# A change to a kernel

A Trainium2 kernel in raw Bass. Each change is traced through the code before it is run; then its result is given, and at the end why.

## The inputs

From the reference program:

~~~python
D_MODEL = 1024
BATCH = 1
SEQ = 512
DEPTH = 2
DEC_BATCH = 1
DEC_SEQ = 32
PAST_LEN = 512
CHUNK = 64
N_RET_HEADS = 4
RET_DK = 128
RET_DV = 256
RET_ROPE_THETA = 10000.0
N_DIFF_HEADS = 8
DIFF_HD = 64
DIFF_ROT = DIFF_HD // 4
ROPE_THETA = 500000.0
Q_BLOCK = 128
D_FF = 2816
CONV_W = 3
EPS = 1e-6
RET_QK = N_RET_HEADS * RET_DK
RET_V = N_RET_HEADS * RET_DV
DIFF_W = N_DIFF_HEADS * 2 * DIFF_HD
SPLITS = (RET_QK, RET_QK, RET_V, RET_V, DIFF_W, DIFF_W, DIFF_W, D_MODEL, D_MODEL)
IN_W = sum(SPLITS)
kernel_name = 'hybrid_retention_diffattn_streaming_step'
_drawn_inputs = setup_inputs
def setup_inputs(seed: int = 0) -> dict:
    key = jax.random.key(seed)
    ks = jax.random.split(key, 24)
    def nrm(k, shape, scale):
        return jax.random.normal(k, shape, jnp.float32) * scale
    return {
        'x_prompt': nrm(ks[0], (BATCH, SEQ, D_MODEL), 1.0),
        'x_sample': nrm(ks[1], (DEC_BATCH, DEC_SEQ, D_MODEL), 1.0),
        'cache_k': nrm(ks[2], (DEPTH, DEC_BATCH, PAST_LEN, N_DIFF_HEADS, 2 * DIFF_HD), 1.0),
        'cache_v': nrm(ks[3], (DEPTH, DEC_BATCH, PAST_LEN, N_DIFF_HEADS, 2 * DIFF_HD), 1.0),
        'state_ret': nrm(ks[4], (DEPTH, DEC_BATCH, N_RET_HEADS, RET_DK, RET_DV), 0.5),
        'state_conv': nrm(ks[5], (DEPTH, DEC_BATCH, CONV_W - 1, 2 * D_FF), 1.0),
        'norm1_g': 1.0 + nrm(ks[6], (DEPTH, D_MODEL), 0.05),
        'w_in': nrm(ks[7], (DEPTH, D_MODEL, IN_W), D_MODEL ** -0.5),
        'ret_norm_g': 1.0 + nrm(ks[8], (DEPTH, RET_DV), 0.05),
        'q_norm_g': 1.0 + nrm(ks[9], (DEPTH, DIFF_HD), 0.05),
        'k_norm_g': 1.0 + nrm(ks[10], (DEPTH, DIFF_HD), 0.05),
        'lambda_q1': nrm(ks[11], (DEPTH, DIFF_HD), 0.1),
        'lambda_k1': nrm(ks[12], (DEPTH, DIFF_HD), 0.1),
        'lambda_q2': nrm(ks[13], (DEPTH, DIFF_HD), 0.1),
        'lambda_k2': nrm(ks[14], (DEPTH, DIFF_HD), 0.1),
        'diff_norm_g': 1.0 + nrm(ks[15], (DEPTH, 2 * DIFF_HD), 0.05),
        'w_branch_a': nrm(ks[16], (DEPTH, RET_V, D_MODEL), RET_V ** -0.5),
        'w_branch_b': nrm(ks[17], (DEPTH, DIFF_W, D_MODEL), DIFF_W ** -0.5),
        'w_out': nrm(ks[18], (DEPTH, D_MODEL, D_MODEL), D_MODEL ** -0.5),
        'norm2_g': 1.0 + nrm(ks[19], (DEPTH, D_MODEL), 0.05),
        'w_up': nrm(ks[20], (DEPTH, D_MODEL, 2 * D_FF), D_MODEL ** -0.5),
        'conv_w': nrm(ks[21], (DEPTH, CONV_W, 2 * D_FF), CONV_W ** -0.5),
        'conv_b': nrm(ks[22], (DEPTH, 2 * D_FF), 0.02),
        'w_down': nrm(ks[23], (DEPTH, D_FF, D_MODEL), D_FF ** -0.5),
    }
def setup_inputs(seed=0):
    import zlib
    import numpy as np
    out = dict(_drawn_inputs(seed))
    spreads = {}
    factors = {'conv_b': 2.787}
    for name, (base, spread) in spreads.items():
        noise = np.random.default_rng([zlib.crc32(name.encode()), seed]).standard_normal(out[name].shape)
        drawn = base * np.exp(spread * noise) if base else spread * noise
        out[name] = __import__('jax').numpy.asarray(drawn.astype(out[name].dtype))
    for name, factor in factors.items():
        out[name] = (out[name] * factor).astype(out[name].dtype)
    return out
~~~

## The kernel

This version passes the check below. Parts that the changes do not touch are left out, as marked.

~~~python
from contextlib import ExitStack
import numpy as np
import concourse.bass as bass
from concourse import mybir
F32 = mybir.dt.float32
F32R = mybir.dt.float32r
ALU = mybir.AluOpType
ACT = mybir.ActivationFunctionType
AX = mybir.AxisListType.X
ds = bass.ds
P = 128
DEPTH = 2
D_MODEL = 1024
SEQ = 512
DEC = 32
PAST = 512
TOK = SEQ + DEC
HALF = TOK // 2
NT = SEQ // P
TILES = NT + 1
ROWS = [P] * NT + [DEC]
RET_HEADS, RET_DK, RET_DV = 4, 128, 256
DIFF_HEADS, DIFF_HD, DIFF_ROT = 8, 64, 16
HW = 2 * DIFF_HD
# ... lines 25 to 28 left out
UC = 256
# ... lines 30 to 62 left out
        np.eye(P, dtype=f), rc.reshape(P, -1), rs.reshape(P, -1), dc.reshape(P, -1), dsn.reshape(P, -1),
# ... lines 64 to 81 left out
class Stream:
    def __init__(self, eng, name, known, seen, handles):
        self.e, self.known, self.seen, self.handles = eng, known, seen, handles
        self.step = name + "_step"
        self.layer = self.index = None
        self.phase = "P"
# ... lines 88 to 94 left out
        self.layer, self.phase, self.index, self.here, self.waited = None, "end", None, {}, {}
# ... lines 96 to 111 left out
    def at(self, sem, key=None, k=None):
        if k is None:
            k = self.known.keys[(self.phase, sem, key)] if self.known else 1
        k = max(k, self.waited.get(sem, k))
        self.waited[sem] = k
        if self.known is None:
            return self.handles(sem), 1
        c = self.known
        if self.phase == "P":
            return self.handles(sem), k
        value = c.per.get("P", {}).get(sem, 0) + k
        if self.phase == "end":
            return self.handles(sem), value + DEPTH * c.layer(sem)
        value += c.start(self.phase).get(sem, 0)
        if c.layer(sem):
            value = self.layer * c.layer(sem) + value
        each = c.per.get(self.phase, {}).get(sem, 0)
        if self.index is not None and each:
            value = self.index * each + value
        return self.handles(sem), value
    def own(self):
        sem, k = self.last or (self.step, self.here.get(self.step, 0))
        return self.at(sem, k=k)
    def up(self, sem, key=None, n=1):
        self.here[sem] = self.here.get(sem, 0) + n
        if key is not None and self.first():
            assert (self.phase, sem, key) not in self.seen.keys, (self.phase, sem, key)
            self.seen.keys[(self.phase, sem, key)] = self.here[sem]
        if n == 1:
            self.last = (sem, self.here[sem])
        return self.handles(sem), n
# ... lines 143 to 145 left out
    def prime(self, sem, n):
        self.e.sem_inc(self.handles(sem), n)
        self.here[sem] = self.here.get(sem, 0) + n
def program(nc, A, known):
# ... lines 150 to 152 left out
    with ctx:
# ... lines 154 to 157 left out
        def sb(name, shape, dt=F32, stack=ctx):
            return stack.enter_context(nc.sbuf_tensor(name, shape, dt))
# ... lines 160 to 168 left out
        rs1 = sb("rs1", [P, TILES])
# ... lines 170 to 174 left out
        hl1 = sb("hl1", [P, KC, 2, TOK], F32R)
# ... lines 176 to 181 left out
        at = 0
# ... lines 183 to 186 left out
        ident = take(P)
# ... lines 188 to 205 left out
        ss = sb("ss", [P, 60])
        ms = sb("ms", [P, 60])
# ... lines 208 to 213 stand in the diff
        mix = ExitStack()
        mer = sb("mer", [P, KC, TOK], F32, mix)
        base = ExitStack()
        with ExitStack() as s:
            rawq = sb("rawq", [P, TILES, UC], F32, s)
        sT_hi = sb("sT_hi", [P, NT * UC], F32R, base)
        rk_sample = sb("rk_sample", [P, UC], F32, base)
        rk = rawq
        with ExitStack() as s:
# ... lines 223 to 226 left out
            vd = sb("vd", [P, TILES, UC], F32, s)
            rawk = sb("rawk", [P, TILES, UC], F32, s)
            prob = sb("prob", [P, 2, 1024], F32, s)
            aT = sb("aT", [P, 2, SEQ], F32, s)
            rt = sb("rt", [P, 2, TILES * 4 * 8], F32, s)
# ... lines 232 to 238 stand in the diff
        osum = rt[0:DEC, 0, 0:HW]
        with ExitStack() as s:
# ... lines 241 to 259 left out
        with ExitStack() as s:
            act = sb("act", [P, FB, 2, GP], F32R, s)
            up = sb("up", [P, 2, 2, GP + 2], F32, s)
            ca = sb("ca", [P, 2, GP], F32, s)
            th = sb("th", [P, GP], F32, s)
            af = sb("af", [P, GP], F32, s)
            cs = sb("cs", [P, 4, 2 * FB], F32, s)
            csT = sb("csT", [4 * 2 * FB, P], F32, s)
        ps = ctx.enter_context(nc.psum_tensor("ps", [P, 4096], F32))
# ... lines 269 to 275 stand in the diff
            return ("mm0", "mm1", "t")[(n + 2) % 3]
        def pv(bank, rows, n, off=0):
            return ps[0:rows, BANK[bank] + off:BANK[bank] + off + n]
        UNITS = dict(S=1, D=4, R=11, M=16, F=FB + KC, G=FB + KC)
        FIRST = dict(S=0, D=1, R=17, M=28, F=44, G=55)
        LEN = dict(S=[UNIT], D=[UNIT] * 4, R=[UNIT] * 11, M=[UNIT] * 16, F=[UNIT] * FB + [DU] * KC, G=[UNIT] * FB + [DU] * KC)
# ... lines 282 to 293 left out
        def slot(phase, j):
            return (j + (phase in ("D", "R", "G"))) % 2
# ... lines 296 to 301 left out
        def cache_load(S, e, l, i, hh, name):
            src = A[f"cache_{name}"][ds(l, 1), 0, :, ds(i * 2 + hh, 1), :].rearrange("a (c p) h d -> p (a c h) d", p=P)
            e.dma_start({"k": kc_n, "v": vc_n}[name][:, :, :], src).then_inc(*S.up(f"cache_{name}{hh}", "in", n=16))
        def kv_store(S, e, l, i, name, buf):
            dst = A[f"new_{name}_prompt"][ds(l, 1), 0, :, ds(i * 2, 2), :].rearrange("a (c p) h d -> p (a c) h d", p=P)
            e.dma_start(dst, buf[:, 0:NT, :].rearrange("p c (h d) -> p c h d", h=2)).then_inc(*S.up("kv_out", (name, 0), n=16))
            dst = A[f"new_{name}_sample"][ds(l, 1), 0, :, ds(i * 2, 2), :].rearrange("a s h d -> s a h d")
            e.dma_start(dst, buf[0:DEC, NT:TILES, :].rearrange("p c (h d) -> p c h d", h=2)).then_inc(
                *S.up("kv_out", (name, 4), n=16))
        def sync_program(S):
            e = S.e
            def load_unit(phase, j, what):
# ... lines 314 to 321 stand in the diff
                    e.wait_ge(*S.at("mm_ready", ("N", j - 2, NT)))
                if phase == "M" and j < 2:
                    e.wait_ge(*S.at("mm_ready", k=-NT - TILES * (1 - j)))
                n, src = what
                s = slot(phase, j)
                for a in (0, n // 2):
                    e.dma_start(raw[:, s, a:a + n // 2], src[:, a:a + n // 2]).then_inc(*S.up(f"raw{s}", n=16))
# ... lines 329 to 333 left out
            e.dma_start(prob[:, :, 0:4 * DIFF_HD], A["lambdas"]).then_inc(*S.up("lambdas", "in", n=16))
            for l in S.layers():
                for phase, _ in ORDER:
                    for i in S.bodies(phase):
# ... lines 338 to 343 left out
                        if phase == "D":
                            for j, what in enumerate(us):
                                load_unit(phase, j, what)
                                if j == 1:
                                    e.wait_ge(*S.at("o_ready", k=0))
                                    e.wait_ge(*S.at("t_ready", k=0))
                                    e.wait_ge(*S.at("pool_step", k=0))
                                    e.wait_ge(*S.at("act_free_o", k=0))
                                    cache_load(S, e, l, i, 0, "k")
                                    cache_load(S, e, l, i, 0, "v")
                            e.wait_ge(*S.at("dve_step", ("rope", "k")))
# ... lines 355 to 361 stand in the diff
                                load_unit(phase, j, what)
                                if j == 1:
# ... lines 364 to 368 left out
                                    e.wait_ge(*S.at("dve_free_o", k=0))
# ... lines 370 to 391 left out
        def pool_program(S):
# ... lines 393 to 401 left out
            def power(n, key, at=0, sem="dve_step"):
# ... lines 403 to 405 left out
            def norm_power(bank):
                e.wait_ge(*S.at(f"dve_free_{bank}", "mean"))
                e.tensor_tensor(rs1[:, :], ms5[:, :], mhalf[:, 0:TILES], ALU.pow).then_inc(*S.up("rs_ready", "rstd"))
            S.prime("w_ready", 4)
            S.prime("pool_step", 1)
            e.memset(mhalf[:, :], -0.5).then_inc(*S.up("pool_step"))
            e.memset(one[:, :], 1.0).then_inc(*S.up("pool_step", "one"))
            e.memset(sTs_x[:, :], 0.0).then_inc(*S.up("pool_step"))
            e.memset(qx[:, :], 0.0).then_inc(*S.up("pool_step"))
            for l in S.layers():
                for _ in S.bodies("S"):
                    lo("S", 1)
                    norm_power("mm1")
                    for s in ("act_step", "dve_step", "cs_out"):
                        e.wait_ge(*S.at(s, k=0))
# ... lines 421 to 427 stand in the diff
                    e.memset(qs[:, :, :], 0.0).then_inc(*S.up("pool_step"))
                for p in S.bodies("D"):
                    if p == 0:
                        lo("D", 1)
# ... lines 432 to 442 left out
                for _ in S.bodies("R"):
                    for j in range(1, UNITS["R"] + 1):
                        lo("R", j)
                        if j % 3 == 2:
                            h = j // 3
                            e.wait_ge(*S.at("dve_step", ("ms", "ret", h)))
                            e.tensor_tensor(rsr[:, :], msr[:, :], mhalf[:, 0:TILES], ALU.pow).then_inc(*S.up("pool_step", ("rstd", "ret", h)))
# ... lines 450 to 464 left out
        def pe_program(S):
            e = S.e
            free = {}
            def acquire(bank, act=0, dve=0):
                if bank not in free:
                    free[bank] = {"act": 0, "dve": 0, "last": ("act", "dve")}
                b = free[bank]
                for who in b["last"]:
                    e.wait_ge(*S.at(f"{who}_free_{bank}", k=b[who]))
                b["last"] = tuple(w for w, n in (("act", act), ("dve", dve)) if n)
                b["act"] += act
                b["dve"] += dve
# ... lines 477 to 482 left out
            def ready(ins, *keys):
                ins.then_inc(*S.up("mm_ready", keys[0]))
# ... lines 485 to 525 left out
            def sample_products(bank, s):
                for c in range(KC):
                    rows = slice(DEC * (c % 4), DEC * (c % 4 + 1))
                    ins = e.matmul(ps[rows, BANK[bank]:BANK[bank] + UC], xs[:, c, :], raw[:, s, c * UC:(c + 1) * UC],
                                   start=(c < 4), stop=(c >= 4))
                return ins
            def raw_here(j):
                e.wait_ge(*S.at(f"raw{slot(S.phase, j)}", k=32 * (j // 2 + 1)))
            def n_tile(j, m, X, act=0, dve=0, chunk=None, bank=None):
                bank = bank or mm_bank()
                acquire(bank, act, dve)
                if m < NT:
                    out = pv(bank, P, UC)
                    for c in range(KC):
# ... lines 540 to 543 left out
                        if chunk:
                            chunk(c, int(m > 1))
                        e.matmul(out, hi, wh, start=(c == 0), stop=False)
                        e.matmul(out, hi, wl, start=False, stop=False)
                        ins = e.matmul(out, lo, wh, start=False, stop=(c == KC - 1))
                    ready(ins, ("N", j, m), *([("end", j)] if m == NT - 1 else []))
# ... lines 550 to 557 stand in the diff
                        n_tile(j, m, X, act=1, dve=1, bank=banks[m])
                    else:
                        n_tile(j, m, X, act=int(not dve), dve=int(dve), chunk=chunk if m in (0, 2) else None, bank=banks[m])
                    if after:
                        after(m)
            def feature_transposes(src, bank, key, act, dve):
# ... lines 564 to 572 left out
            e.wait_ge(*S.at("pool_step", "one"))
            for _ in S.layers():
                for _ in S.bodies("S"):
# ... lines 576 to 590 left out
                    ready(sample_products(S_BANKS[NT], 0), ("N", 0, NT), ("end", 0))
                    stats("mm1")
                for p in S.bodies("D"):
                    start()
                    tile[0] = 1
# ... lines 596 to 602 stand in the diff
                        for c in range(NT):
                            ins = e.transpose(pv("t", P, P, c * P), kc_n[:, c, :], ident)
                        ins.then_inc(*S.up("t_ready", ("kc", hh)))
                    def queries(m):
                        if m == (3 if p == 0 else 1):
                            e.wait_ge(*S.at("tables", k=0))
# ... lines 609 to 615 stand in the diff
                            u = 2 if kind == "g" else 3
                            if kind == "s":
                                raw_here(u)
                            elif t == 0:
# ... lines 620 to 654 left out
                    def scores(n):
                        hh, ib = steps[n]
                        bank = f"s{n % 2}"
                        if ib < NT:
                            acquire(bank, act=1)
                            if n == 0:
                                e.wait_ge(*S.at("dve_free_s0", ("lo", "q", 0)))
                                e.wait_ge(*S.at("dve_free_s0", ("lo", "k", 0)))
                            if n == 5:
                                e.wait_ge(*S.at("dve_free_s1", ("lo", "k", 1)))
                            keys = max(ib + 1, 2) * P
                            for i, (a, b) in enumerate(((0, 0), (0, 1), (1, 0))):
                                for c in range(2):
                                    rows = slice(c * DIFF_HD, (c + 1) * DIFF_HD)
                                    ins = e.matmul(pv(bank, P, keys, c * 512), qdT[rows, hh, a, ib * P:(ib + 1) * P],
                                                   kdT[rows, hh, b, 0:keys], start=(i == 0), stop=(i == 2))
# ... lines 671 to 678 left out
                    def weighted(n):
                        hh, ib = steps[n]
                        e.wait_ge(*S.at("dve_step", ("a", n)))
                        if ib < NT:
                            acquire("t", act=1)
                            for jb in range(ib + 1):
                                ins = e.transpose(pv("t", P, P, jb * P), prob[:, n % 2, jb * P:(jb + 1) * P], ident)
                            ins.then_inc(*S.up("t_ready", ("a", n)))
# ... lines 687 to 694 stand in the diff
                        acquire("o", act=1, dve=int(ib == NT))
                        e.wait_ge(*S.at("act_free_t", ("aT", n)))
                        if ib < NT:
                            if n == 0:
                                e.wait_ge(*S.at("act_free_mm0", ("v", 3)))
                                e.wait_ge(*S.at("act_free_mm1", ("v", 2)))
                            for jb in range(ib + 1):
# ... lines 702 to 713 stand in the diff
                    scores(1)
                    for n in range(10):
# ... lines 716 to 728 left out
                for _ in S.bodies("R"):
                    start()
                    tile[0] = 0
                    for hh in range(RET_HEADS):
# ... lines 733 to 759 left out
                        def outs(ib):
# ... lines 761 to 763 left out
                            if hh == 0 and ib == 1:
                                e.wait_ge(*S.at("osum_done", "osum"))
# ... lines 766 to 808 left out
                for _ in S.bodies("M"):
# ... lines 810 to 834 left out
                    for u in range(4):
                        t_unit(4 + u, hl2, dve=1, before=lambda t, u=u: dif_chunk(2 * u + t // 2) if t % 2 else None,
                               chunk=ret_ready if u == 0 else None)
# ... lines 838 to 853 left out
                def feed_forward(phase):
                    start()
                    for j in range(FB):
                        for t in range(4):
                            t_tile(j, 1 - t // 2, t % 2, hl1, dve=1 + t % 2, bank=UP_BANKS[j % 2][t], last=(t == 3), first=(t == 0),
                                   chunk=half_ready if phase == "F" and j == 0 and t < 2 else None)
# ... lines 860 to 918 left out
        def act_program(S):
            e = S.e
            def hi(phase, j, part):
                n = prep_len(phase, j)
                s = slot(phase, j)
                if part == 0:
                    if phase != "P":
                        if j >= 2:
                            e.wait_ge(*S.at("mm_ready", ("end", j - 2)))
                        else:
                            e.wait_ge(*S.at("mm_ready", k=0))
# ... lines 930 to 934 left out
                e.activation(whi[:, s, a:b], raw[:, s, a:b], ACT.Copy).then_inc(*S.up("hi_ready", ("hi", j, part)))
# ... lines 936 to 948 stand in the diff
            def norm_square(c, part):
# ... lines 950 to 971 left out
            e.wait_ge(*S.at("pool_step", "one"))
# ... lines 973 to 981 left out
            for l in S.layers():
                for _ in S.bodies("S"):
# ... lines 984 to 988 left out
                    for m in range(NT):
                        e.wait_ge(*S.at("mm_ready", ("N", 0, m)))
                        e.activation(rawq[:, m, :], pv(S_BANKS[m], P, UC), ACT.Copy, scale=rs1[:, m:m + 1]).then_inc(
                            *S.up(f"act_free_{S_BANKS[m]}", ("q", m)))
                    rest_copy(S_BANKS[NT], ("N", 0, NT), None)
                for p in S.bodies("D"):
                    def square(buf, name):
                        e.wait_ge(*S.own())
                        e.activation(prob[:, :, :].rearrange("p a b -> p (a b)")[:, 0:TILES * UC],
                                     buf[:, :, :].rearrange("p a b -> p (a b)"), ACT.Square).then_inc(
                                         *S.up("act_step", key=("sq", name)))
                    def key_tile(m):
                        e.wait_ge(*S.at("mm_ready", ("N", 0, m)))
                        e.activation(rawk[:, m, :], pv(D_BANKS["k"][m], P, UC), ACT.Copy, scale=rs1[:, m:m + 1]).then_inc(
                            *S.up(f"act_free_{D_BANKS['k'][m]}", ("k", m)))
                    if p == 0:
                        e.wait_ge(*S.at("kv_out", k=0))
                        key_tile(0)
                        hi("D", 1, 0)
                        hi("D", 1, 1)
                    for s in ("dve_step", "dve_free_o", "kv_out", "o_ready", "t_ready", "dve_free_mm1", "dve_free_s1b",
                              "act_free_mm0", "act_free_mm1", "act_free_t", "act_free_o", "act_free_s0", "act_free_s1"):
# ... lines 1011 to 1016 stand in the diff
                            e.wait_ge(*S.at("qk_sum", ("ss", "q")))
                            square(rawk, "k")
                            hi("D", 2, 0)
                            hi("D", 2, 1)
                        for m in TILE_ORDER:
# ... lines 1022 to 1024 left out
                            if m == 0 and u == 0:
                                hi("D", 1, 0)
                                hi("D", 1, 1)
                            if u == 0 and m < NT:
                                key_tile(m)
                            elif m < NT:
# ... lines 1031 to 1039 stand in the diff
                                    e.wait_ge(*S.at("s_ready", ("q", hh)))
                                    for c in range(2):
                                        rows = slice(c * DIFF_HD, (c + 1) * DIFF_HD)
                                        bank = BANK[f"s{hh}"]
                                        e.activation(qs[rows, hh, c * DEC:(c + 1) * DEC], ps[rows, bank + SEQ:bank + TOK], ACT.Copy,
                                                     scale=DIFF_HD ** -0.5).then_inc(*S.up("act_step", key=("qs", hh, c)))
                                    e.activation(qdT[:, hh, 0, :], pv(f"s{hh}", P, SEQ), ACT.Copy,
                                                 scale=DIFF_HD ** -0.5).then_inc(*S.up(f"act_free_s{hh}", ("q", hh)))
                    def take_filled(n):
                        for kind, tt in filled_at(n):
# ... lines 1050 to 1052 left out
                            if kind == "g":
                                bank = f"mm{(tt + 1) % 2}"
                                e.wait_ge(*S.at("mm_ready", ("T", 2, tt // 2, tt % 2)))
                                e.wait_ge(*S.own())
                                e.activation(mer[:, ds(p * 2 + tt // 2, 1), (tt % 2) * HALF:(tt % 2 + 1) * HALF].rearrange("p a b -> p (a b)"),
                                             pv(bank, P, HALF), ACT.Copy).then_inc(*S.up(f"act_free_{bank}", ("ga", tt)))
# ... lines 1059 to 1061 left out
                            elif kind == "q":
                                bank = f"mm{tt % 2}"
                                e.wait_ge(*S.at("mm_ready", ("N", 3, tt)))
                                if tt == 0:
                                    e.wait_ge(*S.at("s_ready", ("q", 1)))
                                e.activation(rawq[:, tt, :], pv(bank, P, UC), ACT.Copy, scale=rs1[:, tt:tt + 1]).then_inc(
# ... lines 1068 to 1071 left out
                    def exps(n):
# ... lines 1073 to 1078 left out
                        if ib < NT:
                            k = (ib + 1) * P
                            for c in range(2):
                                src = pv(f"s{b}", P, k, c * 512)
# ... lines 1083 to 1092 left out
                    def turn(n):
# ... lines 1094 to 1098 left out
                        if ib < NT:
                            e.activation(aT[:, n % 2, 0:(ib + 1) * P], pv("t", P, (ib + 1) * P), ACT.Copy).then_inc(
                                *S.up("act_free_t", ("aT", n)))
                        else:
                            v = pv("t", P, TILES * 2 * DEC).rearrange("p (c n) -> p c n", c=TILES)
                            e.activation(aTs[:, 0:NT, :], v[:, 0:NT, :], ACT.Copy).then_inc(*S.up("act_free_t"))
                            e.activation(aTs[0:DEC, NT, :], v[0:DEC, NT, :], ACT.Copy).then_inc(
                                *S.up("act_free_t", ("aT", n)))
                    def out(n):
# ... lines 1108 to 1111 left out
                        if ib < NT:
                            e.activation(odif[0:r, ib, ds(p * 2 * HW + hh * HW, HW)], pv("o", r, HW), ACT.Copy, scale=rinv[0:r, n % 4, 0:1]).then_inc(
                                *S.up("act_free_o", key=("o", n)))
                        else:
                            e.activation(osum, ps[DEC:2 * DEC, BANK["o"]:BANK["o"] + HW], ACT.Copy).then_inc(*S.up("act_free_o", key=("o", n)))
                    take_filled(-1)
                    for hh in range(2):
                        e.wait_ge(*S.at("s_ready", ("k", hh)))
                        e.activation(kdT[:, hh, 0, :], pv(f"s{hh}", P, SEQ), ACT.Copy).then_inc(
# ... lines 1121 to 1144 left out
                for _ in S.bodies("R"):
                    prev = None
# ... lines 1147 to 1157 left out
                    for hh in range(RET_HEADS):
                        for u in range(3):
                            if hh == 0 and u == 0:
                                continue
                            for m in TILE_ORDER:
# ... lines 1163 to 1177 left out
                                if m < NT:
                                    e.wait_ge(*S.at("mm_ready", ("N", j, m)))
                                    if u == 2:
                                        e.wait_ge(*S.own())
                                        e.activation(oret[:, 2 * hh:2 * hh + 2, m, :], pv(bank, P, UC).rearrange("p (t d) -> p t d", t=2), ACT.Tanh,
                                                     scale=hr[:, m:m + 1]).then_inc(*S.up(f"act_free_{bank}", key))
# ... lines 1184 to 1190 left out
                                else:
                                    rest_copy(bank, ("N", j, m), prev, scaled=u < 2)
                                    prev = (f"dve_free_{bank}", ("rest", hh, u)) if u < 2 else ("dve_step", ("rest", hh, u))
                                    sample_bank = bank
                                if u == 2 and m == 1:
                                    e.wait_ge(*S.at(f"dve_free_{sample_bank}", ("gsum", hh)))
                                    e.wait_ge(*S.own())
                                    e.activation(oret[0:DEC, 2 * hh:2 * hh + 2, NT, :], rest[:, 0:UC].rearrange("p (t d) -> p t d", t=2), ACT.Tanh,
                                                 scale=hr[0:DEC, NT:TILES]).then_inc(
# ... lines 1200 to 1395 left out
        def dve_program(S):
            e = S.e
            def mean(n, width, key, at=0, sums=None, sem="dve_step"):
                e.wait_ge(*S.own())
                e.tensor_scalar(ms[:, at:at + n], ss[:, at:at + n] if sums is None else sums, 1.0 / width, EPS, ALU.mult, ALU.add).then_inc(
                    *S.up(sem, key=("ms", key)))
            def norm_mean(bank):
                e.wait_ge(*S.at("st_ready", "stats"))
                e.wait_ge(*S.own())
                e.tensor_scalar(ms5[:, 0:NT], pv(bank, P, NT), 1.0 / D_MODEL, EPS, ALU.mult, ALU.add).then_inc(
                    *S.up(f"dve_free_{bank}"))
                e.tensor_scalar(ms5[0:2 * DEC, NT:TILES], pv(bank, 2 * DEC, 1, NT), 1.0 / D_MODEL, EPS, ALU.mult, ALU.add).then_inc(
                    *S.up(f"dve_free_{bank}", "mean"))
            def spread_copy(bank, scale):
                e.wait_ge(*S.at("s_ready", "spread"))
                e.wait_ge(*S.own())
                e.tensor_scalar(spread_rstd[:, :], pv(bank, P, TOK), scale, None, ALU.mult).then_inc(
# ... lines 1413 to 1419 left out
            def norm_sum(c, part):
                e.wait_ge(*S.at("sq_ready", ("sq", c, part)))
                e.wait_ge(*S.own())
                e.tensor_tensor(acc[:, :], acc[:, :], sq[:, c % 2, :], ALU.add).then_inc(*S.up("acc_ready", ("acc", c)))
# ... lines 1424 to 1428 left out
            def normed_samples():
                e.wait_ge(*S.own())
                e.tensor_tensor(xs[:, :, :], hl1[:, :, 0, SEQ:TOK].bitcast(F32), hl1[:, :, 1, SEQ:TOK].bitcast(F32), ALU.add).then_inc(
# ... lines 1432 to 1459 left out
            for l in range(DEPTH):
                v = prob[:, l, 0:4 * DIFF_HD].rearrange("p (a b) -> p a b", a=4)
                e.wait_ge(*S.own())
                e.tensor_tensor(v[:, 0:2, :], v[:, 0:2, :], v[:, 2:4, :], ALU.mult).then_inc(*S.up("dve_step"))
# ... lines 1464 to 1476 stand in the diff
                def layer_lambda(l):
# ... lines 1478 to 1484 left out
                    e.tensor_tensor(lam[:, l:l + 1], lam[:, l:l + 1], lamc[:, l:l + 1], ALU.subtract).then_inc(*S.up("dve_step"))
# ... lines 1486 to 1488 left out
                    e.tensor_copy(sgn[DEC:2 * DEC, l:l + 1], lam[0:DEC, l:l + 1]).then_inc(*S.up("dve_step"))
                    e.wait_ge(*S.own())
                    e.tensor_tensor(gd[:, l:l + 1], vecs[:, l, 18:19], lamc[:, 2 + l:3 + l], ALU.mult).then_inc(*S.up("dve_step"))
                for _ in S.bodies("S"):
                    norm_mean("mm1")
# ... lines 1494 to 1496 left out
                    e.tensor_scalar(hr[:, :], rs1[:, :], 0.5, None, ALU.mult).then_inc(*S.up("dve_step"))
# ... lines 1498 to 1508 stand in the diff
                    def qk_sums(name):
# ... lines 1510 to 1512 left out
                        e.tensor_reduce(ss[:, at:at + 20], prob[:, :, :].rearrange("p a b -> p (a b)")[:, 0:TILES * UC].rearrange(
                            "p (g d) -> p g d", d=DIFF_HD), AX, ALU.add).then_inc(*S.up("qk_sum", key=("ss", name)))
# ... lines 1515 to 1520 left out
                    def qk_apply(buf, name, v):
                        e.wait_ge(*S.at("pool_step", ("rstd", name)))
# ... lines 1523 to 1531 left out
                        e.tensor_tensor(t1, x2, s, ALU.mult).then_inc(*S.up("dve_step"))
                        e.wait_ge(*S.own())
                        e.tensor_tensor(t2, x1, s, ALU.mult).then_inc(*S.up("dve_step"))
                        e.wait_ge(*S.own())
                        e.tensor_tensor(x1, x1, c, ALU.mult).then_inc(*S.up("dve_step"))
                        e.wait_ge(*S.own())
                        e.tensor_tensor(x2, x2, c, ALU.mult).then_inc(*S.up("dve_step"))
                        e.wait_ge(*S.own())
                        e.tensor_tensor(x1, x1, t1, ALU.subtract).then_inc(*S.up("dve_step"))
# ... lines 1541 to 1547 stand in the diff
                    if p:
                        e.wait_ge(*S.at("act_free_o", k=0))
# ... lines 1550 to 1559 stand in the diff
                    qk_apply(rawk, "k", 1)
                    def low_part(buf, name, hh, scale):
                        e.wait_ge(*S.own())
                        e.scalar_tensor_tensor(out=buf[:, hh, 1, :], in0=pv(f"s{hh}", P, SEQ), scalar=scale, in1=buf[:, hh, 0, :].bitcast(F32),
                                               op0=ALU.mult, op1=ALU.subtract).then_inc(*S.up(f"dve_free_s{hh}", ("lo", name, hh)))
# ... lines 1565 to 1571 stand in the diff
                    steps = [(hh, ib) for hh in range(2) for ib in range(TILES)]
                    def maxes(n):
# ... lines 1574 to 1590 left out
                    def combine(n):
# ... lines 1592 to 1597 left out
                        if ib < NT:
# ... lines 1599 to 1604 left out
                            e.scalar_tensor_tensor(out=prob[:, b, 0:k], in0=prob[:, b, 512:512 + k], scalar=rinv[:, n % 4, 2:3], in1=prob[:, b, 0:k], op0=ALU.mult, op1=ALU.add).then_inc(
# ... lines 1606 to 1629 left out
                for _ in S.bodies("R"):
                    e.wait_ge(*S.at("act_free_o", k=0))
                    sum_of_sample(2 * 4 - 1, "osum_done", "osum")
                    for hh in range(RET_HEADS):
                        head = hh
# ... lines 1635 to 1648 left out
                        def value_lo(m):
                            bank = f"mm{(t0 + 5 + m) % 2}"
                            e.wait_ge(*S.at(f"act_free_{bank}", ("vr", hh, m)))
# ... lines 1652 to 1657 left out
                        e.tensor_tensor(t1, x2, s, ALU.mult).then_inc(*S.up("dve_step"))
                        e.wait_ge(*S.own())
                        e.tensor_tensor(t2, x1, s, ALU.mult).then_inc(*S.up("dve_step"))
                        e.wait_ge(*S.own())
                        e.tensor_tensor(x1, x1, c, ALU.mult).then_inc(*S.up("dve_step"))
                        value_lo(0)
                        e.wait_ge(*S.own())
                        e.tensor_tensor(x2, x2, c, ALU.mult).then_inc(*S.up("dve_step"))
                        value_lo(1)
                        e.wait_ge(*S.own())
                        e.tensor_tensor(x1, x1, t1, ALU.subtract).then_inc(*S.up("dve_step"))
                        e.wait_ge(*S.own())
                        e.tensor_tensor(x2, x2, t2, ALU.add).then_inc(*S.up("dve_step", key=("rope", hh)))
# ... lines 1671 to 1679 left out
                        e.tensor_tensor(qx[:, 0:DEC], pv("s0", P, DEC, SEQ), xi[:, head, :], ALU.mult).then_inc(
                            *S.up("dve_step", key=("qx0", hh)))
# ... lines 1682 to 1743 left out
                        e.tensor_tensor(sTs_x[0:DEC, 0:DEC], pv("s0", DEC, DEC), decay[0:DEC, 0:DEC], ALU.mult).then_inc(
                            *S.up("dve_free_s0", ("sTs", hh)))
# ... lines 1746 to 1773 left out
                        e.tensor_tensor(rsr[:, :], rsr[:, :], rs1[:, :], ALU.mult).then_inc(*S.up("dve_step", key=("rsr", hh)))
# ... lines 1775 to 1999 left out
def lay_out(inputs):
# ... lines 2001 to 2027 left out
    rows = np.concatenate([inputs["x_prompt"][0], inputs["x_sample"][0]], axis=0)
# ... lines 2029 to 2057 left out
~~~

## The check

Each version is built for the chip and then run in the instruction-level simulator with its race detector on. The run must end, and the outputs must be finite and agree with the reference within bounds. A version can fail by a data race, a semaphore race, a deadlock, NaN or inf, wrong values, a read of memory that it has not written, or a refusal by the build. The simulator fills memory that was never written with NaN and refuses most reads of bytes that still belong to an earlier tile. The race detector takes semaphore waits and drains, with what follows from them, as order. Queue order serves between TensorE's matmuls and transposes, except in the row-tile case below; on another engine it does not order a compute instruction's write after an earlier compute instruction's read, whatever the distance. It also counts as data races, when nothing orders them, two engines on one PSUM bank and 32-partition quadrant, reads included; two matmuls from different row tiles of one tiling mode into one bank and quadrant; and two Pool instructions in which different Q7 cores both read or both write the same 16 partitions, the cores being counted from each operand's start partition. A wait on an engine's compute instruction covers its earlier compute instructions. Most reads of SBUF or PSUM bytes last written under another tensor's name are refused, padding included.

## Change 1, to the kernel above

~~~diff
--- before.py
+++ after.py
@@ -208,6 +208,7 @@
         rstd = sb("rstd", [P, 60])
         ssr = sb("ssr", [P, TILES, RET_HEADS])
         rest = sb("rest", [DEC, UC])
+        rest_v = sb("rest_v", [DEC, UC])
         odif = sb("odif", [P, TILES, D_MODEL])
         sTs_x = sb("sTs", [P, P])
         qx = sb("qx", [P, P])
@@ -232,7 +233,7 @@
             kc_n = sb("kc_n", [P, NT, HW], F32, s)
             vc_n = sb("vc_n", [P, NT, HW], F32, s)
             kcT = sb("kcT", [P, SEQ], F32, s)
-            aTs = sb("aTs", [P, TILES, 2 * DEC], F32, s)
+            aTs = sb("aTs", [P, TILES + 1, 2 * DEC], F32, s)
             nmax = sb("nmax", [P, 2, 2], F32, s)
             sums = sb("sums", [P, 2, 2], F32, s)
             rinv = sb("rinv", [P, 4, 3], F32, s)
@@ -269,7 +270,7 @@
         BANK = dict(mm0=0, mm1=512, s0=1024, s0b=1536, s1=2048, s1b=2560, t=3072, o=3584)
         UP_BANKS = (("s0", "s1", "s0b", "s1b"), ("mm0", "mm1", "t", "o"))
         M_BANKS = ("mm0", "mm1", "t", "o")
-        D_BANKS = dict(k=("mm0", "mm1", "o", "mm0", "t"), v=("mm1", "mm0", "mm1", "mm0", "o"))
+        D_BANKS = dict(k=("mm0", "mm1", "o", "mm0", "t"), v=("mm1", "mm0", "mm1", "mm0", "s0"))
         TILE_ORDER = (NT,) + tuple(range(NT))
         S_BANKS = ("o", "s0", "s1", "s0b", "s1b")
         def down_bank(n):
@@ -314,8 +315,10 @@
                 e.wait_ge(*S.at("w_ready", k=2 * j - 4))
                 if phase == "D" and j == 1:
                     e.wait_ge(*S.at("mm_ready", k=-NT if S.index else 0))
-                if phase == "D" and j > 1:
-                    e.wait_ge(*S.at("mm_ready", ("N", j - 2, NT)))
+                if phase == "D" and j == 2:
+                    e.wait_ge(*S.at("mm_ready", ("N", 0, NT)))
+                if phase == "D" and j == 3:
+                    e.wait_ge(*S.at("vs_ready", "v"))
                 if phase == "R" and j == 1:
                     e.wait_ge(*S.at("mm_ready", k=-NT))
                 if phase == "R" and j > 1:
@@ -355,7 +358,7 @@
                             kv_store(S, e, l, i, "k", rawk)
                             e.wait_ge(*S.at("act_free_mm1", ("v", 2)))
                             e.wait_ge(*S.at("act_free_mm0", ("v", 3)))
-                            e.wait_ge(*S.at("dve_free_o", ("rest", "v")))
+                            e.wait_ge(*S.at("dve_free_s0", ("rest", "v")))
                             kv_store(S, e, l, i, "v", vd)
                         elif phase == "R":
                             for j, what in enumerate(us):
@@ -421,7 +424,7 @@
                     e.memset(rawq[:, NT, :], 0.0).then_inc(*S.up("pool_step", "zeroed"))
                     e.memset(rawk[:, NT, :], 0.0).then_inc(*S.up("pool_step"))
                     e.memset(vd[:, NT, :], 0.0).then_inc(*S.up("pool_step"))
-                    e.memset(aTs[:, NT, :], 0.0).then_inc(*S.up("pool_step"))
+                    e.memset(aTs[:, NT:, :], 0.0).then_inc(*S.up("pool_step"))
                     e.memset(odif[:, NT, :], 0.0).then_inc(*S.up("pool_step"))
                     e.memset(nmax[:, :, :], 0.0).then_inc(*S.up("pool_step"))
                     e.wait_ge(*S.own())
@@ -550,8 +553,8 @@
                 else:
                     raw_here(j)
                     ready(sample_products(bank, slot(S.phase, j)), ("N", j, m))
-            def n_unit(j, X, dve=False, before=None, after=None, chunk=None, banks=(None,) * TILES):
-                for m in TILE_ORDER:
+            def n_unit(j, X, dve=False, before=None, after=None, chunk=None, banks=(None,) * TILES, order=TILE_ORDER):
+                for m in order:
                     if before:
                         before(m)
                     if m == NT:
@@ -596,7 +599,13 @@
                     def sample_added(m):
                         if D_BANKS["k"][m] == "o":
                             e.wait_ge(*S.at("osum_done", "osum"))
-                    n_unit(0, hl1, before=sample_added, banks=D_BANKS["k"])
+                    def value_sample():
+                        acquire("s0", act=1, dve=1)
+                        raw_here(1)
+                        sample_products("s0", slot("D", 1)).then_inc(*S.up("vs_ready", "v"))
+                    n_unit(0, hl1, before=sample_added, after=lambda m: value_sample() if p and m == NT else None, banks=D_BANKS["k"])
+                    if p == 0:
+                        value_sample()
                     def cached_keys(hh):
                         e.wait_ge(*S.at(f"cache_k{hh}", "in"))
                         acquire("t", act=1)
@@ -609,7 +618,7 @@
                             e.wait_ge(*S.at("dve_step", ("rope", "q")))
                             for hh in range(2):
                                 feature_transposes(lambda m: rawq[:, m, hh * P:(hh + 1) * P], f"s{hh}", ("q", hh), 1, 1)
-                    n_unit(1, hl1, after=queries, banks=D_BANKS["v"])
+                    n_unit(1, hl1, after=queries, banks=D_BANKS["v"], order=range(NT))
                     filled = [0, None]
                     def fill(n):
                         for kind, t, c in FILL[filled[0]:filled[0] + n]:
@@ -687,8 +696,7 @@
                         else:
                             acquire("t", act=2)
                             for c in range(TILES):
-                                ins = e.transpose(pv("t", P, 2 * DEC, c * 2 * DEC),
-                                                  prob[0:2 * DEC, n % 2, c * P:(c + 1) * P], ident[0:2 * DEC, 0:2 * DEC])
+                                ins = e.transpose(pv("t", P, P, c * 2 * DEC), prob[:, n % 2, c * P:(c + 1) * P], ident)
                             ins.then_inc(*S.up("t_ready", ("a", n)))
                     def values(n):
                         hh, ib = steps[n]
@@ -702,12 +710,11 @@
                                 ins = e.matmul(pv("o", P, HW), aT[:, n % 2, jb * P:(jb + 1) * P],
                                                vd[:, jb, hh * HW:(hh + 1) * HW], start=(jb == 0), stop=(jb == ib))
                         else:
-                            e.wait_ge(*S.at("dve_free_o", ("rest", "v")))
+                            e.wait_ge(*S.at("dve_free_s0", ("rest", "v")))
                             e.wait_ge(*S.at(f"cache_v{hh}", "in"))
                             for c in range(TILES):
                                 v = vc_n[:, c, :] if c < NT else vd[:, NT, hh * HW:(hh + 1) * HW]
-                                rows = slice(2 * DEC * (c % 2), 2 * DEC * (c % 2 + 1))
-                                ins = e.matmul(ps[rows, BANK["o"]:BANK["o"] + HW], aTs[:, c, :], v, start=(c < 2), stop=(c >= NT - 1))
+                                ins = e.matmul(pv("o", P, HW), aTs[:, c:c + 2, :].rearrange("p c n -> p (c n)"), v, start=(c == 0), stop=(c == NT))
                         ins.then_inc(*S.up("o_ready", (hh, ib)))
                     fill(2 * FILL_MID)
                     scores(0)
@@ -936,13 +943,13 @@
             def prep(phase, j):
                 hi(phase, j, 0)
                 hi(phase, j, 1)
-            def rest_copy(bank, key, prev, scaled=True):
-                e.wait_ge(*S.at("mm_ready", key))
+            def rest_copy(bank, key, prev, scaled=True, ready="mm_ready", buf=rest):
+                e.wait_ge(*S.at(ready, key))
                 e.wait_ge(*(S.at(*prev) if prev else S.at("dve_step", k=0)))
                 e.wait_ge(*S.own())
                 src = ps[DEC:2 * DEC, BANK[bank]:BANK[bank] + UC]
-                e.activation(rest[:, :], src, ACT.Copy, scale=rs1[DEC:2 * DEC, NT:TILES] if scaled else 1.0).then_inc(
-                    *S.up(f"act_free_{bank}", ("rest",) + key))
+                e.activation(buf[:, :], src, ACT.Copy, scale=rs1[DEC:2 * DEC, NT:TILES] if scaled else 1.0).then_inc(
+                    *S.up(f"act_free_{bank}", ("rest",) + tuple(key)))
             def norm_hi(c, part, g):
                 h = span(part)
                 e.activation(hl1[:, c, 0, h], x[:, c, h], ACT.Copy, scale=g).then_inc(*S.up("h_hi", ("hi", c, part)))
@@ -1011,6 +1018,8 @@
                         e.wait_ge(*S.at(s, k=0))
                     square(rawq, "q")
                     prev = None
+                    def value_rest():
+                        rest_copy("s0", "v", ("dve_free_s0", None, 0), ready="vs_ready", buf=rest_v)
                     for u, (name, buf) in enumerate((("k", rawk), ("v", vd))):
                         if u == 1:
                             e.wait_ge(*S.at("dve_free_t", ("rest", "k")))
@@ -1031,9 +1040,13 @@
                                 e.wait_ge(*S.at("mm_ready", ("N", u, m)))
                                 e.activation(buf[:, m, :], pv(bank, P, UC), ACT.Copy, scale=rs1[:, m:m + 1]).then_inc(
                                     *S.up(f"act_free_{bank}", (name, m)))
-                            else:
+                            elif u == 0:
                                 rest_copy(bank, ("N", u, m), prev)
                                 prev = (f"dve_free_{bank}", ("rest", name))
+                                if p:
+                                    value_rest()
+                            if p == 0 and u == 0 and m == NT - 1:
+                                value_rest()
                             if u == 1 and m == (3 if p == 0 else 2):
                                 e.wait_ge(*S.at("pool_step", k=0))
                                 for hh in range(2):
@@ -1464,13 +1477,13 @@
                 e.wait_ge(*S.own())
                 e.tensor_reduce(lam_sum[:, 2 * l:2 * l + 2], v[:, 0:2, :], AX, ALU.add).then_inc(*S.up("lam_ready"))
             for l in S.layers():
-                def sample_sum(buf, bank, key, *name):
-                    e.wait_ge(*S.at(f"act_free_{bank}", ("rest",) + key))
+                def sample_sum(buf, bank, key, *name, rest=rest, step="dve_step"):
+                    e.wait_ge(*S.at(f"act_free_{bank}", ("rest",) + tuple(key)))
                     for g in (2, 3):
                         e.wait_ge(*S.own())
                         e.scalar_tensor_tensor(out=rest[:, :], in0=ps[g * DEC:(g + 1) * DEC, BANK[bank]:BANK[bank] + UC],
                                                scalar=rs1[0:DEC, NT:TILES], in1=rest[:, :], op0=ALU.mult, op1=ALU.add).then_inc(
-                                                   *S.up("dve_step"))
+                                                   *S.up(step))
                     e.wait_ge(*S.own())
                     e.scalar_tensor_tensor(out=buf, in0=pv(bank, DEC, UC), scalar=rs1[0:DEC, NT:TILES], in1=rest[:, 0:UC],
                                            op0=ALU.mult, op1=ALU.add).then_inc(*S.up(f"dve_free_{bank}", ("rest",) + name))
@@ -1498,11 +1511,8 @@
                     e.wait_ge(*S.at("pool_step", "zeroed"))
                     sample_sum(rawq[0:DEC, NT, :], S_BANKS[NT], ("N", 0, NT), "q")
                 def sum_of_sample(head, sem, key):
-                    for g in (2, 3, 0):
-                        e.wait_ge(*S.own())
-                        ins = e.tensor_tensor(osum if g else odif[0:DEC, NT, head * HW:(head + 1) * HW],
-                                              ps[g * DEC:(g + 1) * DEC, BANK["o"]:BANK["o"] + HW], osum, ALU.add)
-                        ins.then_inc(*(S.up("dve_step") if g else S.up(sem, key)))
+                    e.wait_ge(*S.own())
+                    e.tensor_tensor(odif[0:DEC, NT, head * HW:(head + 1) * HW], pv("o", DEC, HW), osum, ALU.add).then_inc(*S.up(sem, key))
                 for p in S.bodies("D"):
                     lreg = l
                     e.wait_ge(*S.at("pool_step", k=0))
@@ -1541,7 +1551,6 @@
                         e.wait_ge(*S.own())
                         e.tensor_tensor(x2, x2, t2, ALU.add).then_inc(*S.up("dve_step", key=("rope", name)))
                     if p == 0:
-                        S.prime("dve_step", 2)
                         S.prime("osum_done", 1)
                         S.note("osum_done", "osum")
                     qk_sums("q")
@@ -1550,10 +1559,14 @@
                         sum_of_sample(2 * p - 1, "osum_done", "osum")
                     sample_sum(rawk[0:DEC, NT, :], "t", ("N", 0, 4), "k")
                     qk_gain(rawq, 0)
+                    def value_sum():
+                        sample_sum(vd[0:DEC, NT, :], "s0", "v", "v", rest=rest_v, step="vs_step")
                     if p == 0:
                         qk_sums("k")
                         qk_apply(rawq, "q", 0)
+                        value_sum()
                     else:
+                        value_sum()
                         qk_apply(rawq, "q", 0)
                         qk_sums("k")
                     qk_gain(rawk, 1)
@@ -1565,7 +1578,6 @@
                     for hh in range(2):
                         e.wait_ge(*S.at(f"act_free_s{hh}", ("q", hh)))
                         low_part(qdT, "q", hh, DIFF_HD ** -0.5)
-                    sample_sum(vd[0:DEC, NT, :], "o", ("N", 1, 4), "v")
                     for hh in range(2):
                         e.wait_ge(*S.at("act_step", ("khi", hh)))
                         low_part(kdT, "k", hh, 1.0)
~~~

### Trace

1. Inventory, in diff order.
- New `rest_v` [32,256]; `aTs` grows to six 64-column blocks.
- `D_BANKS["v"]` sample entry moves from `o` to `s0`.
- Sync waits for D units 2 and 3 are split; the v store waits on `dve_free_s0`.
- The Pool memset covers `aTs` blocks 4 and 5.
- `n_unit` gains `order`; the new `value_sample` uses s0 and `vs_ready`.
- Sample weight transposes become 128x128; sample value matmuls become M=128.
- ACT `rest_copy` gains `ready` and `buf`, and `value_rest` is added. DVE `sample_sum` gains `rest` and `step` (`vs_step`).
- `sum_of_sample` shrinks to one add, `S.prime("dve_step", 2)` goes, and `value_sum` moves earlier.

2. Space: 1 KiB for `rest_v` and 256 B for `aTs`. The total cannot be formed from the printed lines.

3. Do the widened transposes give the right columns? Chunk c writes t columns 64c to 64c+127. Chunk 1 overwrites 64..127 with its own rows 0..63, and so on; chunk 4 writes 256..383, inside the 512-column bank. The Trainium skill says MATMULs complete in program order, and all are full-array, so no row-tile case arises. ACT reads columns 0..319, each last written by the chunk it belongs to. Rows 0..63 of `prob` land there.

4. Are rows 64..127 of `prob` written and finite? Sample steps are n=4 (slot 0) and n=9 (slot 1), columns 0..639. The square writes flat 0..1279, so all of slot 0 and 0..255 of slot 1. For slot 0, n=2 then writes 0..383 and 512..895, and columns 384..511 keep squares. For slot 1, n=3 writes k=512 for both c, so 0..1023. All carry the name `prob` and are finite. Ordering: PE waits for `("a", n)`, and the DVE work on n-2 and ACT's writes before it precede that. Later writers of the slot already had to follow this transpose for rows 0..63.

5. The value matmul: `aTs[:, c:c+2, :]` for c=0 is blocks 0,1; c=2 is 2,3; c=4 is 4,5, within six blocks. Output rows 0..63 accumulate block c times v_c for all five c, with `start` at c=0 only. Rows 64..127 collect an unused product. Block 4 rows 32..127 and block 5 are zero from `memset(aTs[:, NT:, :])` under the name `aTs`, redone each layer. Row 0..31 plus row 32..63 is what the old four-group sum made, since even and odd c now share the rows.

6. `sum_of_sample`: osum is the ACT copy of rows 32..63; DVE adds rows 0..31, one PSUM input, both at partition 0. It increments only `osum_done` or the passed semaphore. Formerly two `dve_step` increments occurred at p>0 and were primed at p=0; both are gone, so the bodies still agree. `osum_done` stays at one per body: primed at p=0, added at p=1..3.

7. Bank o counts. Before: k tile 2 act 1, v sample act 1 and dve 1, then the values. Now the v sample's acquire, its ACT increment and its DVE increment all leave together. After n=4 the PE expects one DVE release fewer, matching one increment fewer. The line that gives n=4's release is left out, and the diff leaves it alone.

8. Bank s0 counts. `acquire("s0", act=1, dve=1)` is first in D in both orders, with k=0, so it waits for the prior body's readers. Releases: `rest_copy` gives `act_free_s0` 1, `value_sum` gives `dve_free_s0` 1. The query transposes then wait for 1 and 1. Later keys are recorded counts and shift by themselves.

9. Keys are recorded in the first body only, and p=0 and p>0 have different orders. Does any key move? `value_sum` uses `vs_step` for g=2,3 and `dve_free_s0` at the end. In both orders it precedes `low_part("q", 0)`, so `("rest","v")` is count 1. `dve_step` and `qk_sum` see nothing from it. On ACT, `act_free_s0` is raised by `value_rest` before the query copy both ways. On PE, `vs_ready` is separate, so `mm_ready` has the same order each body. Its total falls by one, but `k=-NT` counts from the end, where unit 3 is unchanged.

10. Key spelling: `("rest",) + tuple("v")` is `("rest","v")` on both sides. `tuple(("N",0,4))` is itself. `prev = ("dve_free_s0", None, 0)` gives `at` k=0, the previous body's total.

11. Deadlock at p=0? PE finishes unit 0, then `value_sample` needs raw0 at 32, loaded by sync as j=1 with no dependence on it. ACT copies tile 3, then waits `vs_ready`. Then comes `square(rawk)`, needing `ss q` and the k rest sum. DVE does `qk_sums("k")`, `qk_apply`, `value_sum`. PE reaches `queries(3)` needing rope q and then the s0 release. No cycle.

12. Deadlock at p=1? PE does the unit 0 sample, then `value_sample`; ACT does both rest copies before `hi("D",1,…)`, which the sample product does not need. Sync's load of j=1 waits on counts of the previous body. DVE `value_sum` follows the k sum, then rope q. Sync j=3 waits `vs_ready`, already due. This closes.

13. Raw slot 0 reuse: unit 1 and unit 3 share slot (1+1)%2=0. The new `vs_ready` wait covers the sample product's read, and `w_ready` k=2 remains for the split. Unit 2 overwrites unit 0's slot after `("N",0,NT)`, as before.

14. `vd[0:DEC, NT]` is now written earlier at p>0. Readers: values(9) on PE and the v store. ACT waits `o_ready` and `kv_out` k=0 before `value_rest`, and DVE waits on `act_free_s0`, so both are ordered. At p=0 the Pool memset is covered by DVE's `pool_step` k=0.

15. `rest` and `rest_v` hazards: `rest_v` has one ACT writer and one DVE user per body, linked by `act_free_s0` and the k=0 wait. For `rest`, `prev` after the loop names `("rest","k")`, its true last reader. The q sample copy's line is left out.

16. At u=1, m=NT, ACT falls through with no work, matching PE `order=range(NT)`; `("end",1)` is still raised at m=3. The store and `values` wait for the new `dve_free_s0` key.

17. Weighing: no printed line gives a fault. The riskiest new access is the read of `prob` rows 64..127, closed by the square over 0..1279 and the n=2, n=3 exponentials. Next is the early write to `vd`, closed by ACT's k=0 waits. SBUF space and left-out key uses remain small risks. The forecast is a pass.

Verdict before the run: it passes the check (chance of passing: 86 in 100).

### Result

The version passed the check.

## Why change 1 passed

A near version failed with a data race:

~~~text
PsumBankConflict: PSUM bank conflict (core 0): PE WRITE(ps) and the earlier DVE READ(ps) both use PSUM bank 5, partitions 0-31, and nothing orders them: the earlier instruction is DVE instruction #37 and engine PE is only synchronized with DVE instructions through #36.
[cut]
~~~

From that version to this one (the hunks that bear on the fault; 11 others are left out):

~~~diff
--- before.py
+++ after.py
@@ -267,8 +268,8 @@
             csT = sb("csT", [4 * 2 * FB, P], F32, s)
         ps = ctx.enter_context(nc.psum_tensor("ps", [P, 4096], F32))
-        BANK = dict(mm0=0, mm1=512, s0=1024, s0b=1536, s1=2048, s1b=2560, vs=2816, t=3072, o=3584)
+        BANK = dict(mm0=0, mm1=512, s0=1024, s0b=1536, s1=2048, s1b=2560, t=3072, o=3584)
         UP_BANKS = (("s0", "s1", "s0b", "s1b"), ("mm0", "mm1", "t", "o"))
         M_BANKS = ("mm0", "mm1", "t", "o")
-        D_BANKS = dict(k=("mm0", "mm1", "o", "mm0", "t"), v=("mm1", "mm0", "mm1", "mm0", "vs"))
+        D_BANKS = dict(k=("mm0", "mm1", "o", "mm0", "t"), v=("mm1", "mm0", "mm1", "mm0", "s0"))
         TILE_ORDER = (NT,) + tuple(range(NT))
         S_BANKS = ("o", "s0", "s1", "s0b", "s1b")
@@ -600,7 +601,7 @@
                             e.wait_ge(*S.at("osum_done", "osum"))
                     def value_sample():
-                        acquire("vs", act=1, dve=1)
+                        acquire("s0", act=1, dve=1)
                         raw_here(1)
-                        sample_products("vs", slot("D", 1)).then_inc(*S.up("vs_ready", "v"))
+                        sample_products("s0", slot("D", 1)).then_inc(*S.up("vs_ready", "v"))
                     n_unit(0, hl1, before=sample_added, after=lambda m: value_sample() if p and m == NT else None, banks=D_BANKS["k"])
                     if p == 0:
@@ -669,6 +670,4 @@
                                 e.wait_ge(*S.at("dve_free_s0", ("lo", "q", 0)))
                                 e.wait_ge(*S.at("dve_free_s0", ("lo", "k", 0)))
-                            if n == 3:
-                                e.wait_ge(*S.at("dve_free_vs", ("rest", "v")))
                             if n == 5:
                                 e.wait_ge(*S.at("dve_free_s1", ("lo", "k", 1)))
~~~

The likeliest place to break was the PSUM home of the value sample product. In the near version `BANK` had `s1b=2560` and `vs=2816`. A bank is 512 fp32 columns, so both lie in bank 5 (2560 to 3071). The PE took it with `acquire("vs", act=1, dve=1)`, which waits only on the `vs` semaphores, not on the readers of `s1b`.

The message names a PE write and DVE read #37 on bank 5, partitions 0-31. It does not name the source lines. The pair is likely the first `sample_products("vs", ...)` against the last read of the S body's `sample_sum` on `S_BANKS[NT]`, which is `s1b`. The near version guarded one later sharing, with `if n == 3:` in `scores`, but printed no such wait before `value_sample`.

The passing version uses `s0=1024`. Its 256 columns, 1024 to 1279, lie in bank 2, in which no other name of `BANK` starts. `acquire("s0", act=1, dve=1)` waits for both `act_free_s0` and `dve_free_s0`, and the query transposes must then get past `value_rest` and `value_sum` through the same two semaphores.

The rule, that two engines on one bank and quadrant need an order even at different columns, stands in the check and in the Trainium skill's PSUM page; the message names only the bank and the partitions.

The trace in hindsight. Step 8 decided it: `acquire("s0", act=1, dve=1)` waits for earlier readers, and `value_rest` and `value_sum` each give one release. It counted semaphores but never mapped s0's columns to a bank, where the near version failed.

Step 14's list of readers is short: `values(4)` also reads `vd[:, NT, ...]`, and the same `o_ready` wait covers it. Recounted: `prob` squares cover flat 0..1279, chunk 4 writes 256..383, units 1 and 3 share slot 0, and `w_ready` for j=3 is 2.

Step 4 took the exponentials' destination from left-out lines. Step 7 left n=4's release open, and step 15 the q sample copy. Step 2 left the space total open. The pass settles these for the build and simulator; a chip run is not run. Step 17 ranked the `prob` rows as riskiest and the early `vd` write next, and did not name the bank reuse.

To carry over. When a change moves a PSUM product or adds a bank name, divide the first and the last column of each access by 512 and check that the wait before the first write covers every earlier access by another engine to that physical bank and quadrant, not only the readers counted under the new name.
